# A change to a kernel

A Trainium2 kernel in raw Bass. Each change is traced through the code before it is run; then its result is given, and at the end why.

## The inputs

From the reference program:

~~~python
D_MODEL = 1024
BATCH = 1
SEQ = 512
DEPTH = 2
DEC_BATCH = 1
DEC_SEQ = 512
PAST_LEN = 128
N_MIXERS = 2
RMS_EPS = 1e-6
NEG_BIG = -1e30
A_GROUPS = ((128, 1), (512, 4), (2048, 16))
A_HEADS = 8
A_HEAD_DIM = 128
A_GROUP_WIDTH = A_HEADS * A_HEAD_DIM
A_BRANCH = A_GROUP_WIDTH
A_IN = len(A_GROUPS) * 3 * A_GROUP_WIDTH + A_BRANCH
ALIBI_MAX_EXP = 8.0
B_HEADS = 16
B_NOPE = 64
B_ROPE = 32
B_V = 64
B_Q_LORA = 384
B_KV_LORA = 256
B_BRANCH = B_HEADS * B_V
B_IN = B_Q_LORA + B_KV_LORA + B_ROPE + B_BRANCH
ROPE_THETA = 10000.0
Q_BLOCK = 128
kernel_name = "hybrid_dilated_mla_encoder"
_drawn_inputs = setup_inputs
def setup_inputs(seed: int = 0) -> dict:
    key = jax.random.key(seed)
    ks = jax.random.split(key, 13)
    n_a = (DEPTH + 1) // 2
    n_b = DEPTH // 2
    f32 = jnp.float32
    def nrm(k, shape, scale):
        return jax.random.normal(k, shape, f32) * scale
    return {
        "x_prompt": nrm(ks[0], (BATCH, SEQ, D_MODEL), 1.0),
        "x_sample": nrm(ks[1], (DEC_BATCH, DEC_SEQ, D_MODEL), 1.0),
        "norm_g": 1.0 + nrm(ks[2], (DEPTH, D_MODEL), 0.01),
        "a_w_in": nrm(ks[3], (n_a, D_MODEL, A_IN), D_MODEL ** -0.5),
        "a_w_out": nrm(ks[4], (n_a, A_BRANCH, D_MODEL), A_BRANCH ** -0.5),
        "b_w_in": nrm(ks[5], (n_b, D_MODEL, B_IN), D_MODEL ** -0.5),
        "b_q_norm_g": 1.0 + nrm(ks[6], (n_b, B_Q_LORA), 0.01),
        "b_w_q_up": nrm(ks[7], (n_b, B_Q_LORA, B_HEADS * (B_NOPE + B_ROPE)), B_Q_LORA ** -0.5),
        "b_kv_norm_g": 1.0 + nrm(ks[8], (n_b, B_KV_LORA), 0.01),
        "b_w_kv_up": nrm(ks[9], (n_b, B_KV_LORA, B_HEADS * (B_NOPE + B_V)), B_KV_LORA ** -0.5),
        "b_w_out": nrm(ks[10], (n_b, B_BRANCH, D_MODEL), B_BRANCH ** -0.5),
        "final_norm_g": 1.0 + nrm(ks[11], (D_MODEL,), 0.01),
    }
def setup_inputs(seed=0):
    import zlib
    import numpy as np
    out = dict(_drawn_inputs(seed))
    spreads = {}
    factors = {'norm_g': 8.0, 'b_q_norm_g': 8.0, 'b_kv_norm_g': 8.0, 'final_norm_g': 5.65}
    for name, (base, spread) in spreads.items():
        noise = np.random.default_rng([zlib.crc32(name.encode()), seed]).standard_normal(out[name].shape)
        drawn = base * np.exp(spread * noise) if base else spread * noise
        out[name] = __import__('jax').numpy.asarray(drawn.astype(out[name].dtype))
    for name, factor in factors.items():
        out[name] = (out[name] * factor).astype(out[name].dtype)
    return out
~~~

## The kernel

This version passes the check below. Parts that the changes do not touch are left out, as marked.

~~~python
from contextlib import ExitStack
import concourse.bass as bass
from concourse import mybir
F32 = mybir.dt.float32
F32R = mybir.dt.float32r
ALU = mybir.AluOpType
ACT = mybir.ActivationFunctionType
AX = mybir.AxisListType
P = 128
D = 1024
KT = D // P
S = 512
NB = 2
QT = S // P
NT = NB * QT
# ... lines 16 to 20 left out
HI, LO = 0, 1
SPLIT_PRODUCT = ((HI, HI), (HI, LO), (LO, HI))
# ... lines 23 to 35 left out
SUM_OF = {"s3": ("a11", "a21", ALU.subtract), "s1": ("a21", "a22", ALU.add), "s2": ("s1", "a11", ALU.subtract),
          "s4": ("a12", "s2", ALU.subtract)}
BY_VECTOR = ("a11", "s2", "a12")
KH = KT // 2
# ... lines 40 to 137 left out
    after = {"p1": [("fetch", 0)], "p6": [("fetch", 1)], "p2": [("fetch", 2), ("fetch", 7)],
             "p7": [("fetch", 3), ("half", 0), ("group", 0)], "p5": [("fetch", 4), ("half", 1), ("group", 1)],
             "p4": [("fetch", 5)], "p3": []}
# ... lines 141 to 193 left out
def chunk_major(v, ps, other=None):
# ... lines 195 to 203 left out
def stage_a(nc, io, X, after, ident, minus_half, x_loaded, x_at):
    with ExitStack() as ctx:
        def sb(name, shape, dt=F32):
            return ctx.enter_context(nc.sbuf_tensor(name, shape, dt))
        def sem(name):
            return ctx.enter_context(nc.semaphore(name))
# ... lines 210 to 223 left out
        low, w_low = (over(f"w_low{n}", at["w_low"], [P, 7, KH * P], dt) for n, dt in (("", F32R), ("_raw", F32)))
# ... lines 225 to 249 left out
        bank = [ctx.enter_context(nc.psum_tensor(f"bankA{i}", [P, S], F32)) for i in range(8)]
        x_ps, y_ps, z_ps = bank[0:3]
        sum_ps, turn_ps, o_ps = bank[3:5], bank[5:7], bank[7]
# ... lines 253 to 305 left out
        def rows(half, b, j):
# ... lines 307 to 313 left out
        def group(u, part, width=KH * S):
# ... lines 315 to 331 left out
        def _(sp):
# ... lines 333 to 396 left out
        def _(pool):
# ... lines 398 to 401 left out
            def mix(w):
# ... lines 403 to 411 left out
                one, two, op = SUM_OF[w]
# ... lines 413 to 423 left out
            def take(h, r, c):
# ... lines 425 to 428 left out
                if r == 0 and c == "c12":
                    hi, _ = block_major(hi, src)
# ... lines 431 to 469 left out
        def _(act):
# ... lines 471 to 548 left out
            def weigh_probs(h, b):
                act.wait_ge(scattered, h + 1)
                for g in range(2):
                    for t in range(QT):
                        scale = wt_blk[:, b, t:t + 1] if g == 0 else wt[:, 1, b, t:t + 1]
# ... lines 554 to 622 left out
        def _(dve):
# ... lines 624 to 627 left out
            def scale(i, cols):
# ... lines 629 to 650 left out
            def mix(h, r, w):
# ... lines 652 to 665 left out
                one, two, op = SUM_OF[w]
                dve.tensor_tensor(raw(w), raw(one), raw(two), op).then_inc(mixed, 1)
            def combine(h, r, c):
                p = {"u2": "p6", "u3": "p7", "c22": "p5", "c21": "p4", "c12": "p3"}[c]
                dve.wait_ge(product_done, product_no(h, r, p) + 1)
                if c == "u2":
# ... lines 672 to 678 left out
                    dst, ps, add = part2, y_ps, part1
                elif c == "u3":
                    dst, ps, add = part3, y_ps, part1
                elif c == "c22":
                    dve.wait_ge(combined, combined_no(h, r, "u3") + 1)
                    dst, ps, add = part3, z_ps, part3
                elif c == "c21":
                    dst, ps, add = part1, y_ps, part1
                else:
                    dve.wait_ge(combined, combined_no(h, r, "u2") + 1)
                    dst, ps, add = part2, z_ps, part2
                dst, ps, add = dst[:, :], ps[:, :], add[:, :]
# ... lines 691 to 701 left out
            def first_output(h, r):
                dve.wait_ge(qk_hi, high_no(h, r, "c11") + 1)
                hi, lo, ps = qk[HI][:, 0, 0, :], qk[LO][:, 0, 0, :], x_ps[:, :]
                if r == 0:
                    hi, _ = block_major(hi, ps)
# ... lines 707 to 713 left out
            def edge_scores(rows, slot):
                for i, t in enumerate((0, QT - 1)):
                    half = rows[:, t, i * P:(i + 1) * P].rearrange("p (s j w) -> p s j w", s=2, j=QT)
                    at = 2 * P * (2 * i) + i * P
                    add = bias[:, at:at + P].rearrange("p (s j w) -> p s j w", s=2, j=QT)
                    ps = sum_ps[slot][:, 2 * P * i:2 * P * (i + 1)].rearrange("p (j g w) -> p g j w", g=4, w=16)
                    dve.tensor_tensor(half, ps[:, 0:4:3], add, ALU.add)
            def inner_scores(rows, slot):
                dst = rows.rearrange("p t (h k) -> p (t h) k", h=2)[:, 1:7:5].rearrange("p t (j w) -> p t j w", j=QT)
                add = bias[:, :].rearrange("p (t k) -> p t k", k=P)[:, 1:5:3].rearrange("p t (j w) -> p t j w", j=QT)
                ps = sum_ps[slot][:].rearrange("p (t j u) -> p t j u", t=2, j=QT)[:, :, :, 16:48]
                return dst, add, ps
            def block_scores(h, n):
# ... lines 727 to 730 left out
                rows = prob[:, 0, b]
# ... lines 732 to 859 left out
        def _(pe):
# ... lines 861 to 1046 left out
B_NOPE, B_ROPE, B_V = 64, 32, 64
B_QK = B_NOPE + B_ROPE
B_SCALE = float(B_QK) ** -0.5
# ... lines 1050 to 1052 left out
def stage_b_in(nc, io, X, after, ident, minus_half, keep):
    cT, kT, gateT = keep["cT"], keep["kT"], keep["gateT"]
    with ExitStack() as ctx:
        def sb(name, shape, dt=F32):
            return ctx.enter_context(nc.sbuf_tensor(name, shape, dt))
        def sem(name):
            return ctx.enter_context(nc.semaphore(name))
        hT = [sb(f"hTb{s}", [P, KT, NB * S], F32R) for s in "hl"]
        w = [sb(f"wb{s}", [P, KT * (CKV + B_ROPE) + KT * P], F32R) for s in "hl"]
# ... lines 1062 to 1067 stand in the diff
        gq_col = sb("gq_col", [P, KQ])
        gkv_col = sb("gkv_col", [P, KKV])
        rope_tab = sb("rope_tab", [P, 2, QT, B_ROPE // 2])
        key_rope = scratch[:, 7 * D:8 * D].rearrange("p (i c) -> p i c", i=NT)
        spare = raw[:, KT * (CKV + B_ROPE):]
        rot = spare[:, 0:4 * QT * B_ROPE // 2].rearrange("p (m j c) -> p m j c", m=4, j=QT)
        kr_raw = spare[:, 4 * QT * B_ROPE // 2:4 * QT * B_ROPE // 2 + NT * B_ROPE].rearrange("p (i c) -> p i c", i=NT)
        ss, ms, rstd = after["ss"], after["ms"], after["rstd"]
        stat = sb("stat", [P, 3, 2, NT])
        bank, ring_done = keep["bank"], keep["ring_done"]
        proj_ps, turn_ps = bank[0:4], bank[4:8]
# ... lines 1079 to 1126 left out
        def _(sp):
# ... lines 1128 to 1137 left out
            sp.dma_start(keep["raw_kv"][:, :], io["b_w_kv"][0]).then_inc(next_loaded, 16)
# ... lines 1139 to 1152 left out
        def _(pool):
# ... lines 1154 to 1167 left out
            for g in range(2, KT):
                pool.wait_ge(g_hi, g + 1)
                pool.tensor_tensor(gw_all(LO, g), gateT[:, GATES[g], :], gw_all(HI, g),
                                   ALU.subtract).then_inc(g_split_next, 1)
                if g == 4:
                    for n, (raw_first, cols) in enumerate(((keep["raw_q"], first_q), (keep["raw_kv"], first_kv))):
                        pool.wait_ge(first_hi, n + 1)
                        pool.tensor_tensor(w[LO][:, cols], raw_first[:, :], w[HI][:, cols],
                                           ALU.subtract).then_inc(first_split, 1)
            part = rope[B_NOPE:B_QK]
            pool.wait_ge(rope_parts, 1)
            pool.tensor_tensor(part[:, 0], part[:, 0], part[:, 1], ALU.add).then_inc(rope_sum, 1)
            pool.wait_ge(rope_sum, 1)
        @block.scalar
        def _(act):
            def split_w(c, k):
                act.wait_ge(raw_loaded, 16 * (c + 1))
                cols = slice(k * widths[c], (k + 1) * widths[c])
                act.activation(w[HI][:, cols], raw[:, cols], ACT.Copy).then_inc(w_hi, 1)
            def turn(n, dst, scale=None):
                act.wait_ge(turned, n + 1)
                if scale is None:
                    act.activation(dst, turn_ps[n % 4][:, :], ACT.Copy).then_inc(turn_hi, 1)
                else:
                    act.activation(dst, turn_ps[n % 4][:, :], ACT.Copy, scale=scale).then_inc(turn_hi, 1)
# ... lines 1193 to 1203 left out
            def split_gate(g):
# ... lines 1205 to 1209 left out
                act.activation(gw_all(HI, g), gateT[:, GATES[g], :], ACT.Copy).then_inc(g_hi, 1)
# ... lines 1211 to 1235 left out
                for b in range(NB):
                    for k in range(ktiles[c]):
                        if c or b:
                            latent_turn(c, b, k)
# ... lines 1240 to 1247 stand in the diff
                    act.wait_ge(gate_done, 2 * n + b + 1)
                    act.activation(gateT[:, GATES[n], b * S:(b + 1) * S], proj_ps[(2 * n + b) % 4][:, :], ACT.Exp,
                                   scale=-1.0).then_inc(gate_exp, 1)
                if n + 2 < KT:
                    split_gate(n + 2)
                if n == 2:
                    act.wait_ge(next_loaded, 32)
                    act.activation(w[HI][:, first_q], keep["raw_q"][:, :], ACT.Copy).then_inc(first_hi, 1)
                    act.activation(w[HI][:, first_kv], keep["raw_kv"][:, :], ACT.Copy).then_inc(first_hi, 1)
        @block.vector
        def _(dve):
            def rate(b):
                cols = slice(b * QT, (b + 1) * QT)
                dve.tensor_scalar(ms[:, cols], ss[:, cols], 1.0 / D, RMS_EPS, ALU.mult, ALU.add).then_inc(mean_ready, 1)
            def scale(b, c):
# ... lines 1263 to 1269 left out
            def split_w(c, k):
                cols = slice(k * widths[c], (k + 1) * widths[c])
                dve.wait_ge(w_hi, c * KT + k + 1)
                dve.tensor_tensor(w[LO][:, cols], raw[:, cols], w[HI][:, cols], ALU.subtract).then_inc(w_split, 1)
            def turn(n, hi, lo, scale):
                dve.wait_ge(turn_hi, n + 1)
                dve.scalar_tensor_tensor(lo, turn_ps[n % 4][:, :], scale, hi, ALU.mult,
                                         ALU.subtract).then_inc(turn_taken, 1)
# ... lines 1278 to 1280 left out
            def normalize(c, i):
                n, cols = c * NT + i, (CQ, CKV)[c]
                dve.wait_ge(lat_squared, n + 1)
                dve.tensor_scalar(stat[:, 1, c, i:i + 1], stat[:, 0, c, i:i + 1], 1.0 / cols, RMS_EPS,
                                  ALU.mult, ALU.add).then_inc(lat_mean, 1)
# ... lines 1286 to 1294 left out
            def split_gate(g):
                dve.wait_ge(g_hi, g + 1)
                dve.tensor_tensor(gw_all(LO, g), gateT[:, GATES[g], :], gw_all(HI, g), ALU.subtract).then_inc(g_split, 1)
# ... lines 1298 to 1329 left out
            for b in range(NB):
# ... lines 1331 to 1340 left out
                dve.tensor_tensor(dst[:, :, B_NOPE:B_NOPE + half], rot[:, 0], rot[:, 1], ALU.subtract)
                dve.tensor_tensor(dst[:, :, B_NOPE + half:B_QK], rot[:, 2], rot[:, 3], ALU.add).then_inc(rope_done, 1)
            for c in range(2):
                for b in range(NB):
                    for k in range(ktiles[c]):
                        if c or b:
                            latent_turn(c, b, k)
# ... lines 1348 to 1356 stand in the diff
                    m = 2 * n + b
                    g = gateT[:, GATES[n], b * S:(b + 1) * S]
                    dve.wait_ge(gate_exp, m + 1)
                    dve.tensor_scalar(g, g, 1.0, None, ALU.add).then_inc(gate_step, 1)
# ... lines 1361 to 1365 left out
            dve.wait_ge(ring_done, 1)
# ... lines 1367 to 1370 left out
        def _(pe):
# ... lines 1372 to 1437 left out
            def first_up(ps, ktiles, at, latent_T, b):
# ... lines 1439 to 1445 left out
                ins.then_inc(ring_done, 1)
# ... lines 1447 to 1453 left out
UNITS = ((0, 0), (0, 1), (1, 0), (1, 1))
ORDER = [
    ("q_up", 0, 0), ("fold", -2), ("k_up", 0), ("turn", -1, 0), ("rope", 0, 0), ("q_up", 0, 1), ("y", -4),
    ("turn", -1, 1), ("k_up", 1), ("v_up", 0), ("rope", 0, 1), ("y", -3), ("y", -2), ("score", 0, 0),
    ("weigh", -1, 0), ("score", 0, 1), ("turn", -1, 2), ("score", 0, 2), ("exp", 0, 0), ("v_turn", 0),
    ("weigh", -1, 1), ("exp", 0, 1), ("score", 0, 3), ("norm", 0, 0), ("turn", -1, 3), ("score", 1, 0),
    ("exp", 0, 2), ("norm", 0, 1), ("exp", 0, 3), ("exp", 1, 0), ("norm", 0, 2), ("score", 1, 1), ("norm", 0, 3),
# ... lines 1461 to 1469 stand in the diff
    ("turn", 2, 0), ("exp", 3, 0), ("out", 12), ("turn", 2, 1), ("score", 3, 1), ("out", 13), ("weigh", 2, 0),
    ("split_out", 0), ("norm", 3, 0), ("turn", 2, 2), ("score", 3, 2), ("exp", 3, 1), ("weigh", 2, 1),
    ("turn", 2, 3), ("norm", 3, 1), ("score", 3, 3), ("out", 14), ("exp", 3, 2), ("norm", 3, 2), ("weigh", 2, 2),
    ("exp", 3, 3), ("out", 15), ("split_out", 1), ("weigh", 2, 3), ("norm", 3, 3),
]
FIRST = [
    ("q_up", 0, 0), ("k_up", 0), ("rope", 0, 0), ("q_up", 0, 1), ("k_up", 1), ("v_up", 0), ("score", 0, 0),
    ("v_turn", 0), ("rope", 0, 1), ("score", 0, 1), ("exp", 0, 0), ("score", 0, 2), ("exp", 0, 1), ("norm", 0, 0),
    ("score", 0, 3), ("exp", 0, 2), ("v_up", 1), ("norm", 0, 1), ("score", 1, 0), ("exp", 0, 3), ("norm", 0, 2),
# ... lines 1479 to 1523 left out
RING = 5
EARLY = [("q_up", 0, 0), ("k_up", 0), ("q_up", 0, 1), ("k_up", 1), ("v_up", 0)]
USERS = ("k_up", "q_up", "v_up", "score", "out", "own")
# ... lines 1527 to 1529 left out
def places(banks, kinds):
    first, each, last = ([s for s in steps if s[0] in kinds]
                         for steps in (steps_b(False, True), steps_b(True, True), FINAL))
    assert len(each) % banks == 0
    def place(p, step):
# ... lines 1535 to 1539 left out
        before = len(range(slot, len(first), banks)) - len(each) // banks + n // banks
        return p * len(each) + (len(first) - len(each) + n), slot, p * (len(each) // banks) + before
    return place
ring = places(RING, USERS)
turning = places(2, TURNERS)
def stage_b_heads(nc, io, X, ident, minus_half, keep):
    cT, kT, gateT = keep["cT"], keep["kT"], keep["gateT"]
    with ExitStack() as ctx:
        def sb(name, shape, dt=F32):
# ... lines 1549 to 1555 stand in the diff
        pT = [sb(f"pTb{s}", [P, 2, S], F32R) for s in "hl"]
        o_low = sb("o_low", [P, S])
        y = sb("yb", [P, NB, S])
# ... lines 1559 to 1565 stand in the diff
        wo = [sb(f"wo{s}", [P, D], F32R) for s in "hl"]
        negmax = sb("negmaxb", [P, 4, QT])
        total = sb("total", [P, 4, QT])
        inv = sb("inv", [P, 4, QT])
# ... lines 1570 to 1572 left out
        bank = keep["bank"][4:8] + keep["bank"][0:4]
        ring_ps, turn_ps, o_ps = bank[0:RING], bank[5:7], bank[7]
        q_loaded, kv_loaded, o_loaded = sem("q_loaded"), sem("kv_loaded"), sem("o_loaded")
        q_w_hi, kv_w_hi, o_w_hi = sem("q_w_hi"), sem("kv_w_hi"), sem("o_w_hi")
# ... lines 1577 to 1583 stand in the diff
        turned, turn_hi, turn_taken = sem("turnedb"), sem("turnb_hi"), sem("turnb_taken")
        o_done, o_copied, o_taken = sem("ob_done"), sem("o_copied"), sem("o_taken")
        y_ready, y_hi, y_split = sem("yb_ready"), sem("yb_hi"), sem("yb_split")
        g_loaded, squared, mean_ready = sem("f_g_loaded"), sem("f_squared"), sem("f_mean_ready")
# ... lines 1588 to 1601 left out
        def _(sp):
# ... lines 1603 to 1630 left out
        def _(pool):
            def split(w, raw, hi, ready, n, cols):
                pool.wait_ge(hi, n)
                pool.tensor_tensor(w[LO][:, cols], raw, w[HI][:, cols], ALU.subtract).then_inc(ready, 1)
                pool.wait_ge(ready, n)
            def body(p, steps):
                first = isinstance(p, int) and p == 0
                for s in steps:
# ... lines 1639 to 1645 left out
                    elif s[0] == "q_up" and not (first and s == EARLY[0]):
                        hd, b = s[1:]
                        n = unit(p, 2 * hd + b)
                        part = rope[b][B_NOPE:B_QK]
                        pool.wait_ge(rope_parts, n + 1)
                        pool.tensor_tensor(part[:, 0], part[:, 0], part[:, 1], ALU.add).then_inc(rope_sum, 1)
                        pool.wait_ge(rope_sum, n + 1)
                    elif s[0] == "rope":
                        hd, b = s[1:]
# ... lines 1655 to 1661 stand in the diff
                            split(wkv, raw_kv[:, :], kv_w_hi, kv_w_split, 1, slice(0, KKV * 2 * P))
                    elif s[0] == "norm" and s[2] < QT - 1:
                        u, t = s[1:]
                        n = unit(p, u) * (QT - 1) + t
                        tile = prob[:, u % 2, t, :]
                        pool.wait_ge(inv_ready, unit(p, u) * QT + t + 1)
                        pool.tensor_tensor(tile, tile, inv[:, u, t:t + 1].to_broadcast([P, S]),
                                           ALU.mult).then_inc(prob_ready, 1)
                        pool.wait_ge(prob_ready, n + 1)
                    elif s[0] == "fold" and not by_vector(p, s[1]):
                        n = unit(p, s[1])
                        hd, b = UNITS[s[1] % 4]
                        rows = slice(hd * B_V, (hd + 1) * B_V)
# ... lines 1675 to 1677 left out
                        pool.tensor_tensor(y[rows, b, :], y[rows, b, :], g, ALU.mult).then_inc(y_ready, 1)
                        pool.wait_ge(y_ready, n + 1)
                    elif s[0] == "y" and not by_vector(p, s[1]):
                        n = unit(p, s[1])
                        hd, b = UNITS[s[1] % 4]
                        rows = slice(hd * B_V, (hd + 1) * B_V)
                        pool.wait_ge(y_hi, n + 1)
                        pool.tensor_tensor(yT[LO][rows, b, :], y[rows, b, :], yT[HI][rows, b, :],
                                           ALU.subtract).then_inc(y_split, 1)
# ... lines 1687 to 1695 left out
        def _(act):
            def split(w, raw, loaded, hi, n, cols):
                if loaded is not None:
                    act.wait_ge(loaded[0], loaded[1] * 16)
                act.activation(w[HI][:, cols], raw, ACT.Copy).then_inc(hi, 1)
            def body(p, steps):
                for s in steps:
                    if s[0] in USERS:
                        n, slot, _ = ring(p, s)
                        ps = ring_ps[slot]
                    if s[0] == "split_kv":
                        act.wait_ge(ring_done, ring(p, LAST_KV)[0] + 1)
                        split(wkv, raw_kv[:, :], (kv_loaded, p + 1), kv_w_hi, p + 2, slice(0, KKV * 2 * P))
                    elif s[0] == "split_q":
                        act.wait_ge(ring_done, ring(p, LAST_Q)[0] + 1)
                        split(wq, raw_q[:, :], (q_loaded, p + 1), q_w_hi, p + 2, slice(0, KQ * 2 * P))
                    elif s[0] == "split_out":
                        if not (isinstance(p, int) and p == 0):
                            act.wait_ge(ring_done, ring(p, ("out", (s[1] + 1) * NT - 1))[0] + 1)
                        split(wo, raw_o[:, :], (o_loaded, 2 * p + s[1] + 1), o_w_hi, 2 * p + s[1] + 1,
# ... lines 1716 to 1737 stand in the diff
                        act.wait_ge(ring_done, n + 1)
                        act.activation(vT[:, b, :], ps[:, :], ACT.Copy).then_inc(ring_taken[slot], 1)
                    elif s[0] == "v_turn":
                        b = s[1]
                        n, bank, _ = turning(p, s)
                        act.wait_ge(turned, n + 1)
                        act.activation(v[:, b, :, :, 0:B_V].rearrange("p t h c -> p (t h) c"),
                                       turn_ps[bank][:].rearrange("p (a c) -> p a c", c=B_V),
                                       ACT.Copy).then_inc(turn_hi, 1)
                    elif s[0] == "exp":
                        u, t = s[1:]
                        _, slot, _ = ring(p, ("score", u, t))
                        ps = ring_ps[slot]
                        act.wait_ge(negmax_ready, unit(p, u) * QT + t + 1)
                        act.activation(prob[:, u % 2, t, :], ps[:, :], ACT.Exp, bias=negmax[:, u, t:t + 1],
                                       accum_out=total[:, u, t:t + 1]).then_inc(ring_taken[slot], 1)
                    elif s[0] == "norm" and s[2] == QT - 1:
# ... lines 1755 to 1757 left out
                        act.activation(tile, tile, ACT.Copy, scale=inv[:, u, t:t + 1]).then_inc(last_prob_ready, 1)
                    elif s[0] == "turn":
                        u, kb = s[1:]
                        act.wait_ge(turned, turning(p, s)[0] + 1)
                        act.activation(pT[HI][:, kb % 2, :], turn_ps[turning(p, s)[1]][:, :], ACT.Copy).then_inc(turn_hi, 1)
                    elif s[0] == "fold":
                        N = unit(p, s[1])
                        hd, b = UNITS[s[1] % 4]
                        rows = slice(hd * B_V, (hd + 1) * B_V)
                        act.wait_ge(o_done, N + 1)
                        act.activation(o_low[0:B_V, :], o_ps[B_V:2 * B_V, :], ACT.Copy).then_inc(o_copied, 1)
                    elif s[0] == "y":
                        N = unit(p, s[1])
                        hd, b = UNITS[s[1] % 4]
                        rows = slice(hd * B_V, (hd + 1) * B_V)
                        act.wait_ge(y_ready, N + 1)
                        if at_end(p) and s[1] >= 0:
                            act.wait_ge(ring_done, ring(p, ("out", NT + (b + 1) * QT - 1))[0] + 1)
                        act.activation(yT[HI][rows, b, :], y[rows, b, :], ACT.Copy).then_inc(y_hi, 1)
                    elif s[0] == "square":
                        i = s[1]
                        _, slot, used = ring(p, ("own", NT + i))
                        act.wait_ge(ring_taken[slot], used + 1)
# ... lines 1781 to 1787 left out
        def _(dve):
            def body(p, steps):
                for s in steps:
                    if s[0] in USERS:
                        n, slot, used = ring(p, s)
                        ps = ring_ps[slot]
                    if s[0] == "k_up":
                        b = s[1]
# ... lines 1796 to 1801 stand in the diff
                        hd, b = s[1:]
                        N = unit(p, 2 * hd + b)
                        dve.wait_ge(ring_done, n + 1)
                        if not (isinstance(p, int) and p == 0 and hd == 0):
                            dve.wait_ge(rope_split, N - 1)
                        if not (isinstance(p, int) and p == 0 and s == EARLY[0]):
                            dve.tensor_tensor(rope[b][B_NOPE:B_QK, 0, :], ps[B_NOPE:B_QK, :], table[B_NOPE:B_QK, :],
                                              ALU.mult)
# ... lines 1810 to 1816 stand in the diff
                        b = s[1]
                        n, bank, _ = turning(p, s)
                        dve.wait_ge(turn_hi, n + 1)
                        dve.tensor_tensor(v[:, b, :, :, B_V:2 * B_V].rearrange("p t h c -> p (t h) c"),
                                          turn_ps[bank][:].rearrange("p (a c) -> p a c", c=B_V),
                                          v[:, b, :, :, 0:B_V].rearrange("p t h c -> p (t h) c"),
                                          ALU.subtract).then_inc(turn_taken, 1)
                    elif s[0] == "score":
                        u, t = s[1:]
                        dve.wait_ge(ring_done, n + 1)
                        dve.tensor_reduce(negmax[:, u, t:t + 1], ps[:, :], AX.X, ALU.max,
                                          negate=True).then_inc(negmax_ready, 1)
                        if isinstance(p, int) and p == 0 and s == ("score", 0, 3):
                            dve.wait_ge(q_w_hi, 1)
                            dve.tensor_tensor(wq[LO][:, :], raw_q[:, :], wq[HI][:, :],
                                              ALU.subtract).then_inc(q_w_split, 1)
                    elif s[0] == "norm":
                        u, t = s[1:]
                        _, slot, used = ring(p, ("score", u, t))
                        dve.wait_ge(ring_taken[slot], used + 1)
                        dve.reciprocal(inv[:, u, t:t + 1], total[:, u, t:t + 1]).then_inc(inv_ready, 1)
                    elif s[0] == "turn":
                        u, kb = s[1:]
                        dve.wait_ge(turn_hi, turning(p, s)[0] + 1)
                        dve.tensor_tensor(pT[LO][:, kb % 2, :], turn_ps[turning(p, s)[1]][:, :], pT[HI][:, kb % 2, :],
                                          ALU.subtract).then_inc(turn_taken, 1)
                    elif s[0] == "fold":
                        N = unit(p, s[1])
                        hd, b = UNITS[s[1] % 4]
                        rows = slice(hd * B_V, (hd + 1) * B_V)
                        dve.wait_ge(o_copied, N + 1)
                        dve.tensor_tensor(y[rows, b, :], o_ps[0:B_V, :], o_low[0:B_V, :], ALU.add).then_inc(o_taken, 1)
# ... lines 1849 to 1854 left out
                    elif s[0] == "y" and by_vector(p, s[1]):
                        N = unit(p, s[1])
                        hd, b = UNITS[s[1] % 4]
                        rows = slice(hd * B_V, (hd + 1) * B_V)
# ... lines 1859 to 1861 left out
                        dve.tensor_tensor(yT[LO][rows, b, :], y[rows, b, :], yT[HI][rows, b, :],
                                          ALU.subtract).then_inc(y_split, 1)
                    elif s[0] in ("out", "own"):
                        half, i = divmod(s[1], NT)
                        cols = slice(half * HALF, (half + 1) * HALF)
                        dve.wait_ge(ring_done, n + 1)
                        dve.tensor_tensor(X[:, i, cols], ps[:, :], X[:, i, cols], ALU.add).then_inc(ring_taken[slot], 1)
                    elif s[0] == "rate":
                        cols = slice(s[1], s[2])
                        dve.wait_ge(squared, s[2])
                        dve.tensor_scalar(ms[:, cols], ss[:, cols], 1.0 / D, RMS_EPS, ALU.mult,
                                          ALU.add).then_inc(mean_ready, 1)
# ... lines 1874 to 1882 left out
        def _(pe):
            def free_turning(p, s):
                n, _, used = turning(p, s)
                if not (isinstance(p, int) and p == 0 and used == 0):
                    pe.wait_ge(turn_taken, n - 1)
            def body(p, steps):
                first = isinstance(p, int) and p == 0
                for s in steps:
# ... lines 1891 to 1894 left out
                    if s[0] in USERS:
                        n, slot, used = ring(p, s)
                        ps = ring_ps[slot]
                        if not (first and used == 0):
                            pe.wait_ge(ring_taken[slot], used)
                    if s[0] == "k_up":
# ... lines 1901 to 1907 left out
                        ins.then_inc(ring_done, 1)
                    elif s[0] == "q_up":
                        hd, b = s[1:]
# ... lines 1911 to 1916 left out
                        ins.then_inc(ring_done, 1)
                    elif s[0] == "v_up":
                        b = s[1]
                        for k in range(KKV):
                            for m, (a, z) in enumerate(SPLIT_PRODUCT):
                                ins = pe.matmul(ps[:, :], wkv[a][:, k * 2 * P + P:(k + 1) * 2 * P],
                                                cT[1][z][:, k, b * S:(b + 1) * S],
                                                start=(k == 0 and m == 0), stop=(k == KKV - 1 and m == 2))
                        ins.then_inc(ring_done, 1)
                    elif s[0] == "score":
                        u, t = s[1:]
# ... lines 1928 to 1943 stand in the diff
                        if kb == 0:
                            pe.wait_ge(prob_ready, (unit(p, u) + 1) * (QT - 1))
                            pe.wait_ge(last_prob_ready, unit(p, u) + 1)
                        bank = turning(p, s)[1]
                        for t in range(QT):
                            ins = pe.transpose(turn_ps[bank][:, t * P:(t + 1) * P],
                                               prob[:, u % 2, t, kb * P:(kb + 1) * P], ident[:, :])
                        ins.then_inc(turned, 1)
                    elif s[0] == "v_turn":
                        b = s[1]
                        free_turning(p, s)
                        _, slot, used = ring(p, ("v_up", b))
                        pe.wait_ge(ring_taken[slot], used + 1)
                        bank = turning(p, s)[1]
# ... lines 1958 to 1961 left out
                    elif s[0] == "weigh":
                        u, kb = s[1:]
                        N = unit(p, u)
                        hd, b = UNITS[u % 4]
# ... lines 1966 to 1973 left out
                    elif s[0] in ("out", "own"):
# ... lines 1975 to 1984 left out
                        ins.then_inc(ring_done, 1)
# ... lines 1986 to 1990 left out
def constants(nc, io, X, ident, minus_half, x_loaded):
    with nc.semaphore("filled") as filled, nc.Block() as block:
        @block.sync
        def _(sp):
# ... lines 1995 to 1997 left out
        def _(pool):
            pool.memset(minus_half[:, :], -0.5).then_inc(filled, 1)
            pool.memset(ident[:, :], 0.0).then_inc(filled, 1)
# ... lines 2001 to 2004 left out
def build(nc, io):
    with ExitStack() as ctx:
        x_at = -(-nc.sbuf_base // 32) * 32
        X = ctx.enter_context(nc.sbuf_tensor("X", [P, NT, D], F32))
        ident = ctx.enter_context(nc.sbuf_tensor("ident", [P, P], F32))
        minus_half = ctx.enter_context(nc.sbuf_tensor("minus_half", [P, NT], F32))
        after = {n: ctx.enter_context(nc.sbuf_tensor(f"row_{n}", [P, NT], F32)) for n in ("ss", "ms", "rstd")}
        x_loaded = [ctx.enter_context(nc.semaphore(f"x_loaded{i}")) for i in range(NT)]
        io["y_heads"] = nc.dram_tensor("y_heads", (A_HEADS, NB, P, S), F32, kind="Internal").ap()
        constants(nc, io, X, ident, minus_half, x_loaded)
        stage_a(nc, io, X, after, ident, minus_half, x_loaded, x_at)
# ... lines 2016 to 2022 stand in the diff
                "bank": [inner.enter_context(nc.psum_tensor(f"bankB{i}", [P, S], F32)) for i in range(8)],
# ... lines 2024 to 2033 stand in the diff
    import numpy as np
    slopes = (2.0 ** (-8.0 * np.arange(1, 25) / 24)).astype(np.float32).reshape(3, A_HEADS).astype(np.float64)
    grid = np.arange(S).reshape(P, QT).T.reshape(-1)
# ... lines 2037 to 2110 left out
~~~

## The check

Each version is built for the chip and then run in the instruction-level simulator with its race detector on. The run must end, and the outputs must be finite and agree with the reference within bounds. A version can fail by a data race, a semaphore race, a deadlock, NaN or inf, wrong values, a read of memory that it has not written, or a refusal by the build. The simulator fills memory that was never written with NaN and refuses most reads of bytes that still belong to an earlier tile.

## Change 1, to the kernel above

~~~diff
--- before.py
+++ after.py
@@ -1062,6 +1062,7 @@
         scratch = gateT[:].rearrange("p m t -> p (m t)")
         scaled_x = scratch[:, 0:QT * D].rearrange("p (j d) -> p j d", j=QT)
         early, rope_parts, rope_sum = keep["rope_table"], keep["rope_parts"], keep["rope_sum"]
+        rope_low = keep["rope_low"]
         rope, table = early[:, 0:2 * S].rearrange("p (a t) -> p a t", a=2), early[:, 2 * S:3 * S]
         raw = scratch[:, QT * D:QT * D + KT * CQ]
         g_col = sb("gb_col", [P, KT])
@@ -1240,8 +1241,9 @@
             for b in range(NB):
                 n = TR + b
                 act.wait_ge(turned, n + 1)
-                for par in range(2):
-                    ins = act.activation(kT[HI][B_NOPE:B_QK, par, b, :], turn_ps[n % 4][B_NOPE:B_QK, :], ACT.Copy)
+                for rows in (slice(B_NOPE, B_QK), slice(B_QK, P)):
+                    for par in range(2):
+                        ins = act.activation(kT[LO][rows, par, b, :], turn_ps[n % 4][B_NOPE:B_QK, :], ACT.Copy)
                 ins.then_inc(turn_hi, 1)
             for n in range(KT):
                 for b in range(NB):
@@ -1348,9 +1350,10 @@
             for b in range(NB):
                 n = TR + b
                 dve.wait_ge(turn_hi, n + 1)
-                for par in range(2):
-                    ins = dve.tensor_tensor(kT[LO][B_NOPE:B_QK, par, b, :], turn_ps[n % 4][B_NOPE:B_QK, :],
-                                            kT[HI][B_NOPE:B_QK, par, b, :], ALU.subtract)
+                for group in range(2):
+                    low = rope_low[group * B_ROPE:(group + 1) * B_ROPE, b, :]
+                    ins = dve.tensor_tensor(low, turn_ps[n % 4][B_NOPE:B_QK, :],
+                                            kT[LO][B_NOPE:B_QK, 0, b, :], ALU.subtract)
                 ins.then_inc(turn_taken, 1)
             for n in range(KT):
                 for b in range(NB):
@@ -1461,9 +1464,9 @@
     ("norm", 1, 0), ("weigh", -1, 2), ("q_up", 1, 0), ("weigh", -1, 3), ("fold", -1), ("q_up", 1, 1), ("exp", 1, 1),
     ("out", 0), ("turn", 0, 0), ("v_up", 1), ("out", 1), ("turn", 0, 1), ("score", 1, 2), ("rope", 1, 0), ("out", 2),
     ("v_turn", 1), ("weigh", 0, 0), ("score", 1, 3), ("y", -1), ("turn", 0, 2), ("exp", 1, 2), ("weigh", 0, 1),
-    ("out", 3), ("turn", 0, 3), ("norm", 1, 1), ("score", 2, 0), ("weigh", 0, 2), ("out", 4), ("norm", 1, 2),
-    ("weigh", 0, 3), ("split_kv",), ("exp", 1, 3), ("exp", 2, 0), ("rope", 1, 1), ("norm", 1, 3), ("out", 5),
-    ("out", 6), ("score", 2, 1), ("fold", 0), ("score", 2, 2), ("turn", 1, 0), ("turn", 1, 1), ("score", 2, 3),
+    ("out", 3), ("turn", 0, 3), ("norm", 1, 1), ("weigh", 0, 2), ("out", 4), ("norm", 1, 2),
+    ("weigh", 0, 3), ("split_kv",), ("exp", 1, 3), ("rope", 1, 1), ("norm", 1, 3), ("out", 5),
+    ("score", 2, 0), ("out", 6), ("score", 2, 1), ("exp", 2, 0), ("fold", 0), ("score", 2, 2), ("turn", 1, 0), ("turn", 1, 1), ("score", 2, 3),
     ("norm", 2, 0), ("exp", 2, 1), ("out", 7), ("exp", 2, 2), ("out", 8), ("norm", 2, 1), ("weigh", 1, 0),
     ("turn", 1, 2), ("weigh", 1, 1), ("exp", 2, 3), ("norm", 2, 2), ("turn", 1, 3), ("split_q",), ("norm", 2, 3),
     ("out", 9), ("out", 10), ("out", 11), ("weigh", 1, 2), ("score", 3, 0), ("weigh", 1, 3), ("fold", 1),
@@ -1549,7 +1552,8 @@
             return ctx.enter_context(nc.sbuf_tensor(name, shape, dt))
         def sem(name):
             return ctx.enter_context(nc.semaphore(name))
-        qT = [sb(f"qT{s}", [P, 2, NB, S], F32R) for s in "hl"]
+        q_both = sb("qT", [P, 2, 2, NB, S], F32R)
+        qT = [q_both[:, n] for n in (HI, LO)]
         v = sb("v", [P, NB, QT, 2, 2 * B_V], F32R)
         vT = sb("vTb", [P, NB, S])
         prob = sb("probb", [P, 2, QT, S])
@@ -1559,7 +1563,10 @@
         yT = [sb(f"yTb{s}", [P, NB, S], F32R) for s in "hl"]
         rope_table, rope_parts, rope_sum = keep["rope_table"], keep["rope_parts"], keep["rope_sum"]
         table = rope_table[:, 2 * S:3 * S]
+        rope_at = -(-nc.sbuf_base // 32) * 32
         rope = [rope_table[:, 0:2 * S].rearrange("p (a t) -> p a t", a=2), sb("rope", [P, 2, S])]
+        rope_low = keep["rope_low"]
+        apart = nc.alloc_sbuf_tensor_at("apart", [P, 2 * NB, 2 * P], F32R, offset=rope_at)
         raw_q, raw_kv, raw_o = keep["raw_q"], keep["raw_kv"], sb("raw_o", [P, HALF])
         wq = [sb(f"wq{s}", [P, KQ * 2 * P], F32R) for s in "hl"]
         wkv = [sb(f"wkv{s}", [P, KKV * 2 * P], F32R) for s in "hl"]
@@ -1577,7 +1584,7 @@
         q_w_split, kv_w_split, o_w_split = sem("q_w_split"), sem("kv_w_split"), sem("o_w_split")
         ring_done = keep["ring_done"]
         ring_taken = [sem(f"ring_taken{i}") for i in range(RING)]
-        k_hi, q_hi = sem("k_hi"), sem("q_hi")
+        k_hi, k_twice, q_hi = sem("k_hi"), sem("k_twice"), sem("q_hi")
         rope_hi, rope_split = sem("rope_hi"), sem("rope_split")
         negmax_ready, inv_ready = sem("negmaxb_ready"), sem("inv_ready")
         prob_ready, last_prob_ready = sem("probb_ready"), sem("last_prob_ready")
@@ -1655,7 +1662,9 @@
                         n = unit(p, 2 * hd + b)
                         rows = slice(B_NOPE, B_QK)
                         pool.wait_ge(rope_hi, n + 1)
-                        pool.tensor_tensor(qT[LO][rows, hd, b, :], rope[b][rows, 0, :], qT[HI][rows, hd, b, :],
+                        even = qT[HI][rows, hd, b, :].rearrange("p (n two t) -> p n two t", two=2, t=P)[:, :, 0]
+                        pool.tensor_copy(apart[B_ROPE:2 * B_ROPE, 2 * hd + b].rearrange("p (n t) -> p n t", t=P), even)
+                        pool.tensor_tensor(qT[HI][B_QK:P, hd, b, :], rope[b][rows, 0, :], qT[HI][rows, hd, b, :],
                                            ALU.subtract).then_inc(rope_split, 1)
                         pool.wait_ge(rope_split, n + 1)
                         if first and s == ("rope", 0, 1):
@@ -1716,22 +1725,25 @@
                               slice(s[1] * HALF, (s[1] + 1) * HALF))
                     elif s[0] == "k_up":
                         act.wait_ge(ring_done, n + 1)
-                        for hd in range(2):
-                            ins = act.activation(kT[HI][0:B_NOPE, hd, s[1], :],
-                                                 ps[hd * B_NOPE:(hd + 1) * B_NOPE, :], ACT.Copy)
-                        ins.then_inc(k_hi, 1)
+                        for signal, rows in ((k_hi, slice(0, B_NOPE)), (k_twice, slice(B_NOPE, 2 * B_NOPE))):
+                            for hd in range(2):
+                                ins = act.activation(kT[HI][rows, hd, s[1], :],
+                                                     ps[hd * B_NOPE:(hd + 1) * B_NOPE, :], ACT.Copy)
+                            ins.then_inc(signal, 1)
                         if isinstance(p, int) and p == 0 and s == ("k_up", 1):
                             split(wkv, raw_kv[:, :], None, kv_w_hi, 1, slice(0, KKV * 2 * P))
                             split(wq, raw_q[:, :], None, q_w_hi, 1, slice(0, KQ * 2 * P))
                     elif s[0] == "q_up":
                         hd, b = s[1:]
                         act.wait_ge(ring_done, n + 1)
-                        act.activation(qT[HI][0:B_NOPE, hd, b, :], ps[0:B_NOPE, :], ACT.Copy,
-                                       scale=B_SCALE).then_inc(q_hi, 1)
+                        twice = ps[0:B_NOPE, :].rearrange("p (o t) -> p o t", o=1).to_broadcast([B_NOPE, 2, S])
+                        act.activation(q_both[0:B_NOPE, :, hd, b, :], twice, ACT.Copy, scale=B_SCALE).then_inc(q_hi, 1)
                     elif s[0] == "rope":
                         hd, b = s[1:]
                         act.wait_ge(rope_sum, unit(p, 2 * hd + b) + 1)
-                        act.activation(qT[HI][B_NOPE:B_QK, hd, b, :], rope[b][B_NOPE:B_QK, 0, :],
+                        act.activation(qT[HI][B_NOPE:B_QK, hd, b, :], rope[b][B_NOPE:B_QK, 0, :], ACT.Copy)
+                        odd = rope[b][B_NOPE:B_QK, 0, :].rearrange("p (n two t) -> p n two t", two=2, t=P)[:, :, 1]
+                        act.activation(apart[0:B_ROPE, 2 * hd + b].rearrange("p (n t) -> p n t", t=P), odd,
                                        ACT.Copy).then_inc(rope_hi, 1)
                     elif s[0] == "v_up":
                         b = s[1]
@@ -1796,6 +1808,7 @@
                         dve.wait_ge(k_hi, p * 2 + b + 1)
                         dve.tensor_tensor(kT[LO][0:B_NOPE, 0, b, :], ps[0:B_NOPE, :], kT[HI][0:B_NOPE, 0, b, :],
                                           ALU.subtract)
+                        dve.wait_ge(k_twice, p * 2 + b + 1)
                         dve.tensor_tensor(kT[LO][0:B_NOPE, 1, b, :], ps[B_NOPE:2 * B_NOPE, :],
                                           kT[HI][0:B_NOPE, 1, b, :], ALU.subtract).then_inc(ring_taken[slot], 1)
                     elif s[0] == "q_up":
@@ -1810,7 +1823,7 @@
                             dve.tensor_tensor(rope[b][B_NOPE:B_QK, 1, :], ps[B_QK:P, :], table[B_QK:P, :],
                                               ALU.mult).then_inc(rope_parts, 1)
                         dve.wait_ge(q_hi, N + 1)
-                        dve.scalar_tensor_tensor(qT[LO][0:B_NOPE, hd, b, :], ps[0:B_NOPE, :], B_SCALE,
+                        dve.scalar_tensor_tensor(qT[LO][B_NOPE:2 * B_NOPE, hd, b, :], ps[0:B_NOPE, :], B_SCALE,
                                                  qT[HI][0:B_NOPE, hd, b, :], ALU.mult,
                                                  ALU.subtract).then_inc(ring_taken[slot], 1)
                     elif s[0] == "v_turn":
@@ -1928,16 +1941,25 @@
                         hd, b = UNITS[u]
                         if t == 0:
                             pe.wait_ge(rope_split, unit(p, u) + 1)
-                        for m, (a, z) in enumerate(SPLIT_PRODUCT):
-                            if t == 0 and z == LO:
-                                _, k_slot, k_used = ring(p, ("k_up", b))
-                                pe.wait_ge(ring_taken[k_slot], k_used + 1)
-                            if t == 0 and a == LO:
-                                _, q_slot, q_used = ring(p, ("q_up", hd, b))
-                                pe.wait_ge(ring_taken[q_slot], q_used + 1)
-                            ins = pe.matmul(ps[:, :], qT[a][0:B_QK, hd, b, t * P:(t + 1) * P], kT[z][0:B_QK, hd, b, :],
-                                            start=(m == 0), stop=(m == 2))
-                        ins.then_inc(ring_done, 1)
+                        tile = slice(t * P, (t + 1) * P)
+                        if t % 2 == 0:
+                            _, odd_slot, odd_used = ring(p, ("score", u, t + 1))
+                            if not (first and odd_used == 0):
+                                pe.wait_ge(ring_taken[odd_slot], odd_used)
+                            part = slice(t // 2 * P, (t // 2 + 1) * P)
+                            for group, bank in enumerate((ring_ps[odd_slot], ps)):
+                                rows = slice(group * B_ROPE, (group + 1) * B_ROPE)
+                                pe.matmul(bank[:, :], apart[rows, 2 * hd + b, part], rope_low[rows, b, :],
+                                          start=True, stop=False)
+                        if t == 0:
+                            _, k_slot, k_used = ring(p, ("k_up", b))
+                            pe.wait_ge(ring_taken[k_slot], k_used + 1)
+                        pe.matmul(ps[:, :], qT[HI][:, hd, b, tile], kT[LO][:, hd, b, :], start=False, stop=False)
+                        if t == 0:
+                            _, q_slot, q_used = ring(p, ("q_up", hd, b))
+                            pe.wait_ge(ring_taken[q_slot], q_used + 1)
+                        pe.matmul(ps[:, :], qT[LO][:, hd, b, tile], kT[HI][:, hd, b, :], start=False,
+                                  stop=True).then_inc(ring_done, 1)
                     elif s[0] == "turn":
                         u, kb = s[1:]
                         free_turning(p, s)
@@ -2016,7 +2038,9 @@
         with ExitStack() as inner:
             def sb(name, shape, dt):
                 return inner.enter_context(nc.sbuf_tensor(name, shape, dt))
+            table_at = -(-nc.sbuf_base // 32) * 32
             keep = {
+                "rope_table": sb("rope_table", [P, 3 * S], F32),
                 "cT": [[sb(f"c{n}T{s}", [P, kt, NB * S], F32R) for s in "hl"] for n, kt in (("q", KQ), ("kv", KKV))],
                 "kT": [sb(f"kT{s}", [P, 2, NB, S], F32R) for s in "hl"],
                 "gateT": sb("gateT", [P, B_PAIRS, NB * S], F32),
@@ -2024,10 +2048,10 @@
                 "ring_done": inner.enter_context(nc.semaphore("ring_done")),
                 "rope_parts": inner.enter_context(nc.semaphore("rope_parts")),
                 "rope_sum": inner.enter_context(nc.semaphore("rope_sum")),
-                "rope_table": sb("rope_table", [P, 3 * S], F32),
                 "raw_kv": sb("raw_kv", [P, KKV * 2 * P], F32),
                 "raw_q": sb("raw_q", [P, KQ * 2 * P], F32),
             }
+            keep["rope_low"] = nc.alloc_sbuf_tensor_at("rope_low", [P, NB, S], F32R, offset=table_at)
             stage_b_in(nc, io, X, after, ident, minus_half, keep)
             stage_b_heads(nc, io, X, ident, minus_half, keep)
 def _alibi():
~~~

### Trace

1. The hunks, in the diff's order.
 - `rope_low` alias taken in `stage_b_in`.
 - ACT writes the rope keys into `kT[LO]` rows 64:96 and 96:128.
 - DVE writes the low part into `rope_low` rows 0:64.
 - `ORDER`: `score 2,0` moves behind `out 5`, and `exp 2,0` behind `score 2,1`.
 - `q_both` replaces the two `qT` tensors.
 - `apart` is laid over `rope`; new semaphore `k_twice`.
 - Pool `rope`: a copy into `apart` rows 32:64, and the low part into `qT[HI]` rows 96:128.
 - ACT `k_up` copies twice, `q_up` broadcasts, `rope` also fills `apart` rows 0:32.
 - DVE `k_up` gains a wait; `q_up` writes `qT[LO]` rows 64:128.
 - PE `score`: two K=32 matmuls for a pair of tiles, then two K=128 matmuls.
 - `rope_table` moves first in `keep`; `rope_low` is placed at `table_at`.

2. Is the algebra the same?
 - `qT[HI]` rows hold q nope high (0:64), q rope high (64:96) and q rope low (96:128). `kT[LO]` holds k nope low, then k rope high twice. That gives qh·kl for nope, and qh·kh + ql·kh for rope.
 - `qT[LO]` holds q nope high (0:64) and low (64:128). `kT[HI]` holds k nope high twice. That gives qh·kh + ql·kh for nope.
 - `apart` times `rope_low` gives the missing rope qh·kl.
 - All six products appear once, so the sum matches the old `SPLIT_PRODUCT`.

3. Tile indexing of `apart`. S=512 viewed as (n=2, two=2, t=128): even tiles 0 and 2 go to rows 32:64, odd tiles 1 and 3 to rows 0:32. For t=0, `part` is columns 0:128; for t=2, 128:256. `enumerate((ring_ps[odd_slot], ps))` pairs group 0 (rows 0:32, odd tiles) with the odd bank and group 1 with the even bank. Index `2 * hd + b` is used by writer and reader alike. Both operands start at partition 0 or 32, which the Trainium skill's TensorE page lists as legal row tile positions.

4. Aliased storage. `apart` has 4·256·4 = 4096 bytes, equal to `rope` at 2·512·4. It uses rows 0:64; the printed uses of `rope[1]` are rows 64:96. `rope_low` has 2·512·4 = 4096 bytes over `rope_table` columns 0:1024, rows 0:64; printed uses of `rope[0]` are again rows 64:96, and `table` starts at column 1024. `rope_table` is now evaluated first in the dict, directly after `table_at`, so the offset names it. In these printed uses, partitions stay disjoint. Net SBUF growth is nil apart from alignment.

5. Are all 128 rows written before the K=128 matmuls? `qT[HI]` 0:64 and `qT[LO]` 0:64 come from one ACT broadcast; `qT[HI]` 64:96 from ACT `rope`; 96:128 from Pool, ending in `rope_split`; `qT[LO]` 64:128 from DVE, ending in `ring_taken`. `kT[HI]` 64:128 comes from the `k_twice` copies, which DVE awaits before its `ring_taken`. `kT[LO]` 64:128 comes from `stage_b_in`. PE waits `rope_split`, then `ring_taken[k_slot]`, then `ring_taken[q_slot]`, each before the matmul that needs it. No row stays NaN.

6. Does `rope_split` cover `apart`? ACT's odd copy carries `rope_hi`; Pool waits `rope_hi` before its even copy, and increments `rope_split` on the following subtraction. Pool runs the even copy first; each core works through its instructions in order, and both instructions cover one 32-partition span. The subtraction's completion stands behind the copy's. PE then waits `unit + 1`.

7. Overwrites by the next pass. ACT, DVE and Pool write `qT` and `apart` only after the new `q_up` (directly on `ring_done`, or through `rope_parts` and `rope_sum`). PE issues that `q_up` behind the earlier scores, and matmuls complete in program order. `kT[HI]` rewrites follow `k_up`'s `ring_done` the same way. `rope[b]`, read by ACT's odd copy, is protected by DVE's `rope_split` wait of `N - 1`.

8. Can the early take of the odd bank deadlock? Users of the new `ORDER`, numbered: q00 0, k0 1, q01 2, k1 3, v0 4, s00–s03 5–8, s10 9, s11 10, q10 11, q11 12, o0 13, v1 14, o1 15, s12 16, o2 17, s13 18, o3 19, o4 20, o5 21, s20 22, o6 23, s21 24, s22 25, s23 26, o7–o11 27–31, s30 32, o12 33, s31 34, o13 35, s32 36, s33 37, o14 38, o15 39. Forty users, a multiple of five.
 - The odd tile's previous user is five back: s01→k0, s03→k1, s11→s00 (its `exp 0,0` is listed before `score 1,0`), s13→o0, s21→o3, s23→o5, s31→o9, s33→s30 (`exp 3,0` is listed before `score 3,2`).
 - Every release is listed ahead of the even score. In the old order s20 was 20 and s21 24, whose previous user 19 also came earlier, so the move is not needed for that pair.
 - The moved exp: o7 at 27 needs s20's release; `exp 2,0` is listed before `out 7`. No cycle. `FIRST` is printed only up to unit 1 and `FINAL` not at all; the visible s00 and s02 pairs need only k0 and k1.

9. Moved `exp 2,0` rewrites `prob[:, 0, 0]`. It depends on s20's `ring_done`, and PE issues s20 after `turn 0,3`, so unit 0's reads are finished.

10. Accumulation. `start=True` in the odd bank clears bits in that bank only; users between s20 and s21 hold other slots, so the later `start=False` matmuls add onto it. Both K=32 matmuls of a pair target different banks, so row tiles 0 and 32 of one pair do not meet in one bank.

11. `k_up` neighbours. ACT signals `k_hi` after two copies, then reads `ps[0:64]` and `ps[64:128]` again. DVE waits only `k_hi` before reading `ps[0:B_NOPE, :]`. So DVE and ACT may read the same bank and quadrants together. The Trainium skill's PSUM page counts read against read as a collision on the chip. Is memory content at risk by ordering? Neither writes the bank, DVE writes `kT[LO]` while ACT writes `kT[HI]` rows 64:128, and `k_twice` precedes `ring_taken`, so the bank is not reused early. Only a detector that counts two reads as a bank conflict would object.

12. Operand legality. DVE's subtraction in `stage_b_in` and its `q_up` operation each take one PSUM and one SBUF input; Pool touches SBUF only and both of its inputs start at partition 64; ACT's stride-0 source stays in one bank. The added DVE wait makes no cycle, as ACT reaches `k_twice` without DVE.

13. Weighing. Algebra, coverage, aliases and visible slot order hold. The riskiest new access is the early matmul into the odd bank; `pe.wait_ge(ring_taken[odd_slot], odd_used)` closes it. The open risk is the shared read in step 11, a B if read pairs count as conflicts; after it, the unprinted schedules. The forecast is a pass with moderate confidence.

Verdict before the run: it passes the check (chance of passing: 60 in 100).

### Result

The version failed with a data race.

~~~text
PsumBankConflict: PSUM bank conflict (core 0): DVE READ(bankB5) and the earlier Activation READ(bankB5) both use PSUM bank 5, partitions 0-31, and nothing orders them: the earlier instruction is Activation instruction #1118 and engine DVE is only synchronized with Activation instructions through #1117.
Prior Instruction I-8444 : ACT Activation out=[dt.float32r@kTh_set+131072:[[2048, 64], [1, 512]]] in=[dt.float32@bankB5_set:[[512, 64], [1, 512]], 0, 1, 0] func=ActivationFunctionType.Copy 
Current Instruction I-9018 : DVE TensorTensor wait:S[k_hi]>=1 out=[dt.float32r@kTl_set:[[2048, 64], [1, 512]]] in=[dt.float32@bankB5_set:[[512, 64], [1, 512]], dt.float32r@kTh_set:[[2048, 64], [1, 512]]] op=AluOpType.subtract 
~~~

## Trying a fix

Step 11 found this fault: DVE's `k_up` subtraction waits for `k_hi` only, which covers Activation through #1117, while copy #1118 into `kT[HI]` rows 64:128 still reads bankB5, partitions 0-31. The first DVE read has to stand behind `k_twice`.

~~~diff
--- before.py
+++ after.py
@@ -1807,7 +1807,7 @@
                         b = s[1]
                         dve.wait_ge(k_hi, p * 2 + b + 1)
+                        dve.wait_ge(k_twice, p * 2 + b + 1)
                         dve.tensor_tensor(kT[LO][0:B_NOPE, 0, b, :], ps[0:B_NOPE, :], kT[HI][0:B_NOPE, 0, b, :],
                                           ALU.subtract)
-                        dve.wait_ge(k_twice, p * 2 + b + 1)
                         dve.tensor_tensor(kT[LO][0:B_NOPE, 1, b, :], ps[B_NOPE:2 * B_NOPE, :],
                                           kT[HI][0:B_NOPE, 1, b, :], ALU.subtract).then_inc(ring_taken[slot], 1)
~~~

`k_twice` rises on the last of ACT's four `k_up` copies, so both DVE reads of the bank now follow every ACT read of it. The count is unchanged, and ACT reaches that increment without DVE, so the move adds no cycle and no space. What remains is what the stopped run could hide: the early odd-bank matmul in the unprinted parts of `FIRST` and `FINAL`, and the storage shared by `apart` and `rope_low`. A pass is likely. Chance of passing: 83 in 100.

The patched version passed the check.

The pass confirms that the read conflict between ACT and DVE was the one fault the check met; the patched version was not run on a chip. The moved wait cures it and leaves the rest of the change standing. It gives up the overlap of DVE's first subtraction with ACT's third and fourth copies. Only the third had to be kept apart, since the fourth reads `ps[64:128]`. The `k_hi` wait is now redundant.

## Why change 1 failed

The deciding rule is in the message and on the Trainium skill's PSUM page: two engines may not touch one bank and quadrant at once, reads included. Before the change ACT made only two copies in `k_up`, and `k_hi` was on the last of them, so DVE's wait stood behind every ACT read.

A chip could be harmed where the two reads overlap in time: the page records wrong data and error 1004 for overlapping ScalarE and VectorE reads (this kernel on a chip: not run).

The trace in hindsight. Step 11 found the exact pair and cited the page's read-against-read rule, then set it aside: "Only a detector that counts two reads as a bank conflict would object." It asked instead whether any bytes were overwritten or the bank reused early, which is not what the rule is about. The page says that colliding reads mostly get wrong data on the chip, so that sentence is false for the silicon, and the detector used here is one that counts two reads. The result reports this PSUM bank conflict as a data race.

Step 13 repeated the error with "if read pairs count as conflicts", and named the early odd-bank matmul as the riskiest access, though it did keep the shared read as its open risk. A recount of step 8's slots agrees with the printed `ORDER`, and the patched version, which leaves that matmul and the order of steps alone, passed. No second fault showed.

To carry over. When a change adds more reads of a PSUM bank on one engine, check that the semaphore which lets another engine into a quadrant of that bank is raised by the last of the reads in that quadrant, or by an instruction that completes after it; two reads collide just as a read and a write do.
